# A change to a kernel

A Trainium2 kernel in raw Bass. Each change is traced through the code before it is run; then its result is given, and at the end why.

## The inputs

From the reference program:

~~~python
D_MODEL = 1024
BATCH = 1
SEQ = 256
DEPTH = 2
DEC_BATCH = 8
DEC_SEQ = 8
PAST_LEN = 1024
PAGE_SIZE = 128
N_A_LAYERS = DEPTH // 2
N_B_LAYERS = DEPTH - N_A_LAYERS
POOL_WINDOWS = (2, 4, 8, 16)
N_POOL_GROUPS = len(POOL_WINDOWS)
POOL_GROUP_DIM = D_MODEL // N_POOL_GROUPS
POOL_STATE = max(POOL_WINDOWS) - 1
N_HEADS = 16
HEAD_DIM = D_MODEL // N_HEADS
N_KV_HEADS = 4
HEADS_PER_KV = N_HEADS // N_KV_HEADS
CMP_BLOCK = 32
CMP_STRIDE = 16
CMP_HIDDEN = 2 * HEAD_DIM
SEL_BLOCK = 64
N_SEL = 16
WINDOW = 512
Q_BLOCK = 128
SEL_Q_BLOCK = 64
N_PAGED_SLOTS = 4
ROPE_THETA = 10000.0
SCALE = HEAD_DIM ** -0.5
N_GROUPS = 4
EXPERTS_PER_GROUP = 4
N_EXPERTS = N_GROUPS * EXPERTS_PER_GROUP
D_EXPERT = 512
TOP_K_INNER = 2
EPS = 1e-6
NEG = -1e30
TINY = 1e-30
BIG = 1e4
kernel_name = 'yoco_pool_nsa_hmoe_step'
~~~

The reference program's inputs, by name, type and shape:

~~~text
x_prompt: float32 [1, 256, 1024]
x_sample: float32 [8, 8, 1024]
state_pool: float32 [1, 8, 15, 1024]
cache_kv: float32 [80, 128, 4, 4, 64]
page_table: int32 [8, 8]
state_win: float32 [8, 512, 2, 4, 64]
norm_mix: float32 [2, 1024]
norm_ffn: float32 [2, 1024]
pool_w: float32 [1, 4, 256, 256]
pool_scale: float32 [1, 1024]
kv_norm: float32 [1024]
w_kv: float32 [1024, 1536]
k_norm: float32 [3, 64]
cmp_pe: float32 [2, 32, 64]
cmp_w1: float32 [2, 2048, 128]
cmp_b1: float32 [2, 128]
cmp_w2: float32 [2, 128, 64]
w_qg: float32 [1, 1024, 1072]
q_norm: float32 [1, 64]
w_o: float32 [1, 1024, 1024]
router_group: float32 [2, 1024, 4]
router_expert: float32 [2, 1024, 16]
w_gate_up: float32 [2, 16, 1024, 1024]
w_down: float32 [2, 16, 512, 1024]
~~~

## The kernel

This version passes the check below. Parts that the changes do not touch are left out, as marked.

~~~python
import math
from contextlib import ExitStack, contextmanager
import concourse.bass as bass
from concourse import mybir
F32 = mybir.dt.float32
F32R = mybir.dt.float32r
I32 = mybir.dt.int32
ALU = mybir.AluOpType
ACT = mybir.ActivationFunctionType
AX = mybir.AxisListType
P = 128
D = 1024
KD = D // P
# ... lines 14 to 33 left out
NE, NG, EPG, FE = 16, 4, 4, 512
# ... lines 35 to 76 left out
    PE = 45152
# ... lines 78 to 110 left out
        M = {}
# ... lines 112 to 121 left out
        M["ps"] = [ctx.enter_context(nc.psum_tensor(f"bank{i}", [P, 512], F32)) for i in range(8)]
# ... lines 123 to 161 left out
def const(M, name, rows=P):
    table, at, w = CONST[name]
    return M[table][0:rows, at:at + w]
def keep_streaming(nc, M, bank, n):
    for _ in range(n):
        nc.tensor.matmul(M["ps"][bank][:, 0:2 * P], const(M, "ident"), M["C"][:, 0:2 * P], start=True, stop=True)
# ... lines 168 to 239 left out
def pool_mixer(nc, I, O, M):
    A, H, XT, ps, ahead = M["A"], M["H"], M["XT"], M["ps"], M["ahead"]
# ... lines 242 to 246 left out
    S = STATE * NSEQ
    with ExitStack() as ctx:
# ... lines 249 to 256 left out
        projected, added, stored = sem("pool_projected"), sem("pool_added"), sem("pool_stored")
# ... lines 258 to 311 left out
        def _(dve):
# ... lines 313 to 328 left out
            for i, rows in enumerate(TILE_ROWS):
                for half in range(2):
# ... lines 331 to 334 left out
                    V.tensor_tensor(H[0:rows, i, cols], H[0:rows, i, cols], prod[0:rows, cols], ALU.add).then_inc(added, 1)
            dve.wait_ge(added, 2 * NT)
        @block.tensor
        def _(pe):
# ... lines 339 to 354 left out
            for i, rows in enumerate(TILE_ROWS):
                for half in range(2):
                    n = 2 * i + half
                    if n >= 4:
                        pe.wait_ge(added, n - 3)
# ... lines 360 to 375 left out
PAIRS = NE // 2
# ... lines 377 to 395 left out
def last_unit_at(layer, place):
    last = UNITS * PAIRS - 1
# ... lines 398 to 420 left out
def ffn_front(nc, I, M, R, layer):
    H, XT, ps, stat, XP = M["H"], M["XT"], M["ps"], M["stat"], R["xp"]
# ... lines 423 to 427 left out
    with ExitStack() as ctx:
# ... lines 429 to 491 left out
        def _(pe):
# ... lines 493 to 526 left out
            if layer:
                keep_streaming(nc, M, 7, 9)
# ... lines 529 to 537 left out
            if layer:
                keep_streaming(nc, M, 7, 8)
# ... lines 540 to 607 left out
def low_part(nc, dve, M, R, high, i, done):
    H, XP, stat, rows = M["H"], R["xp"], M["stat"], TILE_ROWS[i]
    if high is not None:
# ... lines 611 to 654 left out
    st.add(V.tensor_scalar(over[:, :, :], rank[:, :, :], float(CAP), None, ALU.is_ge))
    st.add(V.tensor_tensor(over[:, :, :], over[:, :, :], comb[:, :, :], ALU.mult))
    flag, count, hit = R["list"][0:1, 0:NE], R["list"][0:1, NE:2 * NE], R["route"][0:1, 0:MAXOVER * NE]
    st.add(V.tensor_scalar(flag, R["total"][0:1, :], float(CAP), None, ALU.is_gt))
    st.add(V.tensor_copy(count, flag))
    step = 1
    while step < NE:
        tmp = R["route"][0:1, MAXOVER * NE:MAXOVER * NE + NE]
        st.add(V.tensor_copy(tmp, count))
        st.add(V.tensor_tensor(count[:, step:], tmp[:, step:], tmp[:, 0:NE - step], ALU.add))
        step *= 2
    hitv = hit.rearrange("p (k e) -> p k e", k=MAXOVER)
    ranked = const(M, "experts", 1)[:, 0:MAXOVER].unsqueeze(2).broadcast_to([1, MAXOVER, NE])
    st.add(V.tensor_tensor(hitv, count.unsqueeze(1).broadcast_to([1, MAXOVER, NE]), ranked, ALU.subtract))
    st.add(V.tensor_scalar(hit, hit, 1.0, None, ALU.is_equal))
    st.add(V.tensor_tensor(hitv, hitv, flag.unsqueeze(1).broadcast_to([1, MAXOVER, NE]), ALU.mult))
    st.add(V.tensor_tensor(hitv, hitv, const(M, "experts", 1).unsqueeze(1).broadcast_to([1, MAXOVER, NE]), ALU.mult))
    ids = R["list"][0:1, 2 * NE:2 * NE + MAXOVER]
    st.add(V.tensor_reduce(ids, hitv, AX.X, ALU.add))
    st.add(V.tensor_copy(R["over"][0:1, 0:MAXOVER], ids))
    V.tensor_copy(R["over"][0:1, MAXOVER:MAXOVER + 1], count[:, NE - 1:NE]).then_inc(listed, 1)
def reach(eng, sem, value):
    if value > 0:
        eng.wait_ge(sem, value)
def moe(nc, I, O, M, R, layer):
    H, ps, XP, RW = M["H"], M["ps"], R["xp"], M["ring"]
    ident, slots = const(M, "ident"), const(M, "slots")
    unit_in, used, early_hidden = M["unit_in"], M["unit_used"], M["ahead"]
    FH = FE // 2
    NM = 2 * NT
    with ExitStack() as ctx:
        def sb(name, shape, dtype=F32):
            return ctx.enter_context(nc.sbuf_tensor(f"moe{layer}_{name}", shape, dtype))
        SG = sb("gather", [P, NT, BATCH * CAP], F32R)
        XS = piece(M, RING * 2 * D, P, KD, BATCH * CAP)
        SIL, HR = sb("silu", [P, 2, FH]), sb("hidden", [P, 2, FH])
        HT = sb("hiddenT", [P, 2, 2, P])
        ST = sb("scatter", [P, TOK], F32R)
        YP = sb("down_parts", [P, 2, 2, FE], F32R)
        WS = sb("slot_weight", [P, 2])
        sem = lambda n: new_sem(nc, M, f"moe{layer}_{n}")
        sg, gathered, xs = sem("gather_ready"), sem("rows_gathered"), sem("gatheredT_ready")
        silu, hid, hturned, ht = sem("silu_ready"), sem("hidden_ready"), sem("hidden_turned"), sem("hiddenT_ready")
        sturned, st_ready, ws = sem("scatter_turned"), sem("scatter_ready"), sem("slot_weight_ready")
        exp_in, exp_out, weighed, wchain = sem("exp_asked"), sem("exp_done"), sem("weights_ready"), sem("weights_chain")
        lowest, gT, gi = sem("later_low_ready"), M["gT"], (1, 4)[layer]
        down_half = sem("down_first_half")
        yh, yl, scattered, added = sem("down_high"), sem("down_low"), sem("scattered"), sem("added")
        ident_in = sem("ident_rounded")
        words = M["ring"][:, :, :, :].rearrange("p r a n -> p (r a n)")
        def part(at, *dims):
            n = dims[0] * dims[1]
            at += KD * TOK + Map.WQG
            return words[:, at:at + n].rearrange("p (k n) -> p k n", k=dims[0])
        GU, DN = part(0, KD, 2 * FE), part(KD * 2 * FE, NF, D)
        end = KD * 2 * FE + NF * D
        XO, SO, HO = part(end, KD, TOK), part(end + KD * TOK, NF, TOK), part(end + (KD + NF) * TOK, NF, TOK)
        x_in, w_in, turn = sem("over_x_landed"), sem("over_weights_landed"), sem("over_turn")
        o_pair, o_silu, o_hid, y_ready, y_added = (sem("over_gate_up_ready"), sem("over_silu_ready"), sem("over_hidden_ready"),
                                                   sem("over_y_ready"), sem("over_y_added"))
        DG = part(end + (KD + 2 * NF) * TOK, NT, P)
        diag, wide, normed = sem("over_scales_on_diagonal"), sem("over_scales_spread"), sem("over_x_normed")
        listed, over_done, y_stored, comb, stat = (sem("over_listed"), sem("over_done"), sem("y_stored"), R["comb_over"],
                                                   M["stat"])
        block = ctx.enter_context(nc.Block())
        def over_count(eng):
            eng.wait_ge(listed, 1)
            return eng.value_load(R["over"][0:1, MAXOVER:MAXOVER + 1], min_val=0, max_val=MAXOVER)
        def over_list(eng, n, body, before=None, behind=None):
            with eng.If(n > 0):
                if before:
                    before()
                with eng.Fori(0, MAXOVER) as k:
                    with eng.If(n > k):
                        e = eng.value_load(R["over"][0:1, bass.ds(k, 1)], min_val=0, max_val=NE - 1)
                        body(k, e)
                if behind:
                    behind()
        def landings(n):
            return 16 * (n // RING + 1)
# ... lines 735 to 741 stand in the diff
            return UNITS * (e // 2) + 4 * (e % 2) + 4
        @block.sync
        def _(sp):
            if layer == 0:
                sp.wait_ge(early_hidden.hidden, 6)
                for n in range(early_hidden.FREE + 2, RING):
                    load_unit(sp, I, M, layer, n)
                early_hidden.store(sp, M, 2, early_hidden.last.rearrange("p k n -> p (k n)"))
                for stored in early_hidden.stored[1:]:
                    sp.wait_ge(stored, 16)
                load_unit(sp, I, M, layer, early_hidden.FREE)
            for n in range(RING if layer == 0 else 0, UNITS * PAIRS):
                if layer and n in PRELOADED + EARLY:
                    continue
                reach(sp, used, n - RING + 1)
                load_unit(sp, I, M, layer, n)
            if layer == 0:
                words = RW[:, :, :, :].rearrange("p r a n -> p (r a n)")
                for c in range(3):
                    at = KD * TOK + Map.WKV + c * 4096
                    sp.wait_ge(used, last_unit_at(0, (at + 4095) // (2 * D)) + 1)
                    sp.dma_start(words[:, at:at + 4096], I["kv_columns"][c]).then_inc(M["kv_in"][c], 16)
            def load_x():
                sp.wait_ge(used, UNITS * PAIRS)
                sp.dma_start(XO[:, :, :].rearrange("p k t -> p (k t)"), M["spill"]).then_inc(x_in, 16)
            def load(k, e):
                sp.wait_ge(turn, k + 1)
                for w, src in ((GU, I["gate_up_units"]), (DN, I["down_units"])):
                    sp.dma_start(w[:, :, :].rearrange("p (u k) n -> p u (k n)", k=2),
                                 src[layer][bass.ds(e, 1)].rearrange("a u p n -> p (a u) n")).then_inc(w_in, 16)
            def over_ended():
                sp.wait_ge(over_done, 1)
            over_list(sp, over_count(sp), load, load_x, over_ended)
            if layer:
                for i, rows in enumerate(TILE_ROWS):
                    dst = O["y_prompt"][0, i * P:(i + 1) * P, :] if i < 2 else O["y_sample"].rearrange("b t d -> (b t) d")
                    sp.wait_ge(added, NM * (PAIRS - 1) + NT + i + 1)
                    sp.dma_start(dst, H[0:rows, i, :]).then_inc(y_stored, 16)
                sp.wait_ge(y_stored, 16 * NT)
        @block.tensor
        def _(pe):
            def gather(b, c):
                n = KD * b + c
                if c == 0:
                    if b:
                        pe.wait_ge(st_ready, BP * b)
                        pe.wait_ge(ws, 2 * BP * b)
                        pe.wait_ge(added, NM * (BP * b - 1))
                reach(pe, xs, n - 2)
                for part, i in ((0, 0), (1, 0), (0, 1), (1, 1), (0, 2)):
                    if c == 0 and part == 0:
                        pe.wait_ge(sg, NT * b + i + 1)
                    if n == 0 and i + part == 2:
                        pe.wait_ge(lowest, i)
# ... lines 796 to 806 stand in the diff
                    if k % 2 == 0:
                        pe.wait_ge(unit_in[n % RING], landings(n))
                    if x == 0:
                        pe.wait_ge(xs, KD * b + k + 1)
                    w = RW[:, place_of(layer, n), k % 2].rearrange("p (u g n) -> p u g n", u=2, g=2)
                    for g in range(2):
                        last = pe.matmul(ps[e % 2][g * CAP:(g + 1) * CAP, :], XS[:, k, x * CAP:(x + 1) * CAP],
# ... lines 814 to 824 stand in the diff
                for t in range(2):
                    last = pe.transpose(ps[2][:, t * P:(t + 1) * P], HR[:, e % 2, t * P:(t + 1) * P], ident)
                last.then_inc(hturned, 1)
            def turn_scatter(p):
                cols = slice((2 * p % BATCH) * CAP, (2 * p % BATCH + 2) * CAP)
                pe.wait_ge(xs, gathered_by(p))
                reach(pe, st_ready, p)
                reach(pe, ws, 2 * p)
                if p == 0:
                    pe.wait_ge(ident_in, 1)
                    pe.wait_ge(weighed, 1)
                for i, rows in enumerate(TILE_ROWS):
                    last = pe.matmul(ps[6][:, i * TURNED:i * TURNED + 2 * NE + rows], SG[0:rows, i, cols],
                                     R["parts"][0:rows, i, 0:2 * NE + rows], start=True, stop=True)
                last.then_inc(sturned, 1)
# ... lines 840 to 845 stand in the diff
                    pe.wait_ge(unit_in[(n + 1) % RING], landings(n + 1))
                    for half in range(2):
                        for c in range(2):
                            for x in range(2):
                                last = pe.matmul(ps[3 + half][x * CAP:(x + 1) * CAP, :],
                                                 HT[:, x, c, m * CAP:(m + 1) * CAP],
                                                 RW[:, place_of(layer, n + x), c, half * 512:(half + 1) * 512],
                                                 start=(m + c == 0), stop=(m + c == NF // 2))
                                if half == 1 and c == 1:
                                    last.then_inc(used, 1)
                        if half == 0 and m == NF // 2 - 1:
                            last.then_inc(down_half, 1)
            def scatter(p, m):
                t, half = step(p, m)
                rows = TILE_ROWS[t]
                if p == PAIRS - 1 and m == NT:
                    pe.wait_ge(yl, 2 * p + 2)
                if m == 0:
                    pe.wait_ge(yl, 2 * p + (2 if p < PAIRS - 1 else 1))
                    pe.wait_ge(st_ready, p + 1)
                    pe.wait_ge(xs, gathered_by(min(p + 1, PAIRS - 1)))
# ... lines 867 to 876 stand in the diff
                last.then_inc(scattered, 1)
            if layer == 0:
                early_hidden.hide(nc, pe, M, 16, 24)
# ... lines 880 to 891 stand in the diff
                scatter(PAIRS - 1, m)
            def over_expert(k, e):
                pe.wait_ge(turn, k + 1)
                pe.wait_ge(x_in, 16)
                pe.wait_ge(w_in, k * 32 + 32)
                for f in range(NF):
                    for u in range(2):
                        for c in range(KD):
                            last = pe.matmul(ps[2 * f + u][:, 0:TOK], GU[:, c, u * FE + f * P:u * FE + (f + 1) * P],
                                             XO[:, c, :], start=(c == 0), stop=(c == KD - 1))
                    last.then_inc(o_pair, 1)
                pe.wait_ge(o_hid, k * NF + NF)
                for t, rows in enumerate(TILE_ROWS):
                    for half in range(2):
                        for f in range(NF):
                            last = pe.matmul(ps[2 * t + half][0:rows, :], HO[:, f, t * P:t * P + rows],
                                             DN[:, f, half * 512:(half + 1) * 512], start=(f == 0), stop=(f == NF - 1))
                        last.then_inc(y_ready, 1)
            def spread_scales():
                pe.wait_ge(diag, NT)
                for i, rows in enumerate(TILE_ROWS):
                    last = pe.matmul(ps[7][:, i * P:i * P + rows], const(M, "ones", rows), DG[0:rows, i, 0:rows],
                                     start=True, stop=True)
# ... lines 915 to 921 stand in the diff
            def copy_gathered(b):
                for c in range(KD):
                    n = KD * b + c
                    act.wait_ge(gathered, n + 1)
                    if c == 0 and b:
                        act.wait_ge(used, gate_up_used(BATCH * b - 1))
                    A.activation(XS[:, c, :], ps[5 + n % 3][:, 0:BATCH * CAP], ACT.Copy, scale=gT[:, gi, c:c + 1]).then_inc(xs, 1)
            def silu_of(e):
                act.wait_ge(used, gate_up_used(e))
                reach(act, hid, e - 1)
                act.activation(SIL[:, e % 2, :], ps[e % 2][:, 0:FH], ACT.Silu).then_inc(silu, 1)
            def copy_hidden(e):
                act.wait_ge(hturned, e + 1)
                if e >= 2:
                    act.wait_ge(used, UNITS * (e // 2))
                A.copy(HT[:, e % 2].rearrange("p t s -> p (t s)"), ps[2][:, 0:2 * P]).then_inc(ht, 1)
            def copy_scatter(p):
                act.wait_ge(sturned, p + 1)
                reach(act, scattered, NM * p)
                turns = ps[6][:, 0:2 * TURNED].rearrange("p (i n) -> p i n", i=2)[:, :, 2 * NE:]
                A.copy(ST[:, 0:SEQ].rearrange("p (i n) -> p i n", i=2), turns)
                A.copy(ST[:, SEQ:TOK], ps[6][:, 2 * TURNED + 2 * NE:2 * TURNED + 2 * NE + NEWTOK]).then_inc(st_ready, 1)
            def down_high(p):
                act.wait_ge(down_half, p + 1)
                act.wait_ge(ws, 2 * p + 2)
                reach(act, scattered, NM * p)
                for half in range(2):
                    if half:
                        act.wait_ge(used, UNITS * (p + 1))
                    A.activation(YP[:, half, 0, :], ps[3 + half][:, :], ACT.Copy, scale=WS[:, p % 2:p % 2 + 1])\
                        .then_inc(yh, 1)
            T = router_tables(R)
            act.wait_ge(exp_in, 1)
            act.activation(T["gsub"], T["gsub"], ACT.Exp).then_inc(exp_out, 1)
            act.wait_ge(exp_in, 2)
            act.activation(T["diff"], T["diff"], ACT.Exp).then_inc(exp_out, 1)
            if layer == 0:
                for m in range(4, 6):
                    early_hidden.copy(nc, act, M, m, early_hidden.last[:, m - 4])
            for p in range(PAIRS):
                if p % BP == 0:
                    copy_gathered(p // BP)
                silu_of(2 * p)
                silu_of(2 * p + 1)
                copy_hidden(2 * p)
                copy_hidden(2 * p + 1)
                copy_scatter(p)
                down_high(p)
            def over_expert(k, e):
                for f in range(NF):
                    act.wait_ge(o_pair, k * NF + (f + 1))
                    act.activation(SO[:, f, :], ps[2 * f][:, 0:TOK], ACT.Silu).then_inc(o_silu, 1)
            over_list(act, over_count(act), over_expert)
        @block.vector
        def _(dve):
            V = nc.vector
            def build_gather(b, i):
                if i == 0:
                    reach(dve, sturned, BP * b)
                V.tensor_tensor(SG[:, i, :].rearrange("p (r k) -> p r k", r=BATCH),
                                slots.unsqueeze(1).broadcast_to([P, BATCH, CAP]),
                                R["rank"][:, i, BATCH * b:BATCH * (b + 1)].unsqueeze(2).broadcast_to([P, BATCH, CAP]),
                                ALU.is_equal).then_inc(sg, 1)
            def hidden_of(e):
                dve.wait_ge(silu, e + 1)
                reach(dve, hturned, e - 1)
                V.tensor_tensor(HR[:, e % 2, :], SIL[:, e % 2, :], ps[e % 2][:, FH:], ALU.mult).then_inc(hid, 1)
            def slot_weights(p):
                dve.wait_ge(sturned, p + 1)
                reach(dve, yl, 2 * (p - 1))
                dve.wait_ge(st_ready, p + 1)
                for x in range(2):
                    r = slice(x * CAP, (x + 1) * CAP)
                    mine = ps[6][r, 0:NT * TURNED].rearrange("p (i n) -> p i n", i=NT)[:, :, 4 * p + 2 * x:4 * p + 2 * x + 2]
                    V.tensor_reduce(WS[r, p % 2:p % 2 + 1], mine, AX.XY, ALU.add).then_inc(ws, 1)
            def down_low(p):
                for half in range(2):
                    dve.wait_ge(yh, 2 * p + half + 1)
                    V.scalar_tensor_tensor(YP[:, half, 1, :], ps[3 + half][:, :], WS[:, p % 2:p % 2 + 1],
                                           YP[:, half, 0, :].bitcast(F32), ALU.mult, ALU.subtract).then_inc(yl, 1)
            def add_sums(p, lo, hi):
                for m in range(lo, hi):
                    t, half = step(p, m)
                    rows = TILE_ROWS[t]
                    dve.wait_ge(scattered, NM * p + m + 1)
                    hv = H[0:rows, t, half * 512:(half + 1) * 512]
                    V.tensor_tensor(hv, scatter_bank(p, m)[0:rows, :], hv, ALU.add).then_inc(added, 1)
            build_gather(0, 0)
            for i in range(1, NT):
                build_gather(0, i)
                low_part(nc, dve, M, R, None, i, lowest)
            V.tensor_copy(R["parts"][:, :, 2 * NE:], ident.unsqueeze(1).broadcast_to([P, NT, P])).then_inc(ident_in, 1)
# ... lines 1014 to 1024 stand in the diff
                        build_gather((p + 1) // BP, i)
                down_low(p)
            def over_expert(k, e):
                for f in range(NF):
                    dve.wait_ge(o_silu, k * NF + (f + 1))
                    nc.vector.tensor_tensor(HO[:, f, :], ps[2 * f + 1][:, 0:TOK], SO[:, f, :], ALU.mult).then_inc(o_hid, 1)
                for t, rows in enumerate(TILE_ROWS):
                    for half in range(2):
                        dve.wait_ge(y_ready, k * (2 * NT) + (2 * t + half + 1))
                        hv = H[0:rows, t, half * 512:(half + 1) * 512]
                        c = comb[0:rows, t, bass.ds(e, 1)]
                        nc.vector.scalar_tensor_tensor(hv, ps[2 * t + half][0:rows, :], c, hv, ALU.mult, ALU.add)\
                            .then_inc(y_added, 1)
                dve.wait_ge(y_added, k * (2 * NT) + 2 * NT)
                nc.vector.memset(SO[0:1, 0, 0:1], 0.0).then_inc(turn, 1)
            def first_turn():
                for i, rows in enumerate(TILE_ROWS):
                    nc.vector.tensor_scalar(DG[0:rows, i, :], ident[0:rows, :], stat[0:rows, 12 + i:13 + i], None, ALU.mult)\
                        .then_inc(diag, 1)
                dve.wait_ge(wide, 1)
                dve.wait_ge(x_in, 16)
                for k in range(KD):
                    nc.vector.scalar_tensor_tensor(XO[:, k, :], XO[:, k, :], gT[:, gi, k:k + 1], ps[7][:, 0:TOK], ALU.mult,
                                                   ALU.mult).then_inc(normed, 1)
                dve.wait_ge(normed, KD)
                nc.vector.memset(SO[0:1, 0, 0:1], 0.0).then_inc(turn, 1)
            n = over_count(dve)
            add_sums(PAIRS - 1, 0, NM)
            dve.wait_ge(added, NM * PAIRS)
            def last_turn():
                nc.vector.memset(SO[0:1, 0, 0:1], 0.0).then_inc(over_done, 1)
            over_list(dve, n, over_expert, first_turn, last_turn)
def view(M, at, *dims):
    n = 1
    for d in dims:
        n *= d
    names = "abcd"[:len(dims)]
    if at < Map.UPPER:
        assert at + n <= Map.UPPER
        v = M["arena"][:, KD * TOK + at:KD * TOK + at + n]
    else:
        v = M["A"][:, at - Map.UPPER:at - Map.UPPER + n]
    if len(dims) == 1:
        return v
    return v.rearrange(f"p ({' '.join(names)}) -> p {' '.join(names)}", **dict(zip(names, dims)))
def stage_attention(nc, I, O, M):
    M["weights_in"] = M["kv_in"] + [new_sem(nc, M, f"projection_weights_landed{c}") for c in range(2)]
    M["rows_stored"] = new_sem(nc, M, "projection_rows_stored")
    M["cmp_weights_in"], M["cmp_rows_in"] = new_sem(nc, M, "compression_weights_landed"), new_sem(nc, M, "chunk_rows_landed")
    M["cmp_small_in"] = new_sem(nc, M, "compression_small_landed")
    M["raw_in"] = [new_sem(nc, M, f"raw_pages_landed{s}") for s in range(2)]
    M["sequence_in"] = [new_sem(nc, M, f"sequence_landed{s}") for s in range(2)]
    M["gained"], M["rooted"] = new_sem(nc, M, "head_gains_entered"), new_sem(nc, M, "head_roots_ready")
    M["roped"] = new_sem(nc, M, "rows_roped")
    project(nc, I, O, M)
    prompt = PromptHeads(nc, M)
    samples(nc, I, O, M, prompt)
    attend_prompt(nc, I, M, prompt)
def head_batches(M, i):
    HEADS, QR = view(M, Map.HEADS, NT, 24, HD), view(M, Map.QROPE, NT, NH, HD)
    KV4, WN2 = view(M, Map.KVROWS, NT, 4, NKV * HD), view(M, Map.WINROWS, NT, 2, NKV * HD)
    rows, r = TILE_ROWS[i], slice(0, TILE_ROWS[i])
    if i < NT - 1:
        to = [view(M, at, 2, HPG, SEQ)[:, :, :, i * P:(i + 1) * P] for at in (Map.QNT, Map.QRT)]
        keys = view(M, Map.KTP, 4, SEQ)[:, :, i * P:(i + 1) * P]
    else:
        to = [view(M, at, 2, HPG, NEWTOK) for at in (Map.QSN, Map.QSR)]
        keys = view(M, Map.KTN, 4, NEWTOK)
    batches = []
    for src, at, dst in ((HEADS, 8, to[0]), (QR, 0, to[1])):
        for j in range(2):
            first = at + 2 * HPG * j
            batches.append(([src[r, i, first + 2 * h:first + 2 * h + 2, :].rearrange("p g d -> p (g d)") for h in range(HPG)],
                            rows, dst[:, j]))
    batches.append(([src[:, j * P:(j + 1) * P] for src in (KV4[r, i, 2], WN2[r, i, 0]) for j in range(2)], rows, keys))
    return batches
def rotate_heads(nc, dve, st, M, i, gained, roped):
    V, stat, r = nc.vector, M["stat"], slice(0, TILE_ROWS[i])
    rows, KW = TILE_ROWS[i], NKV * HD
    cos = const(M, "cos").rearrange("p (i d) -> p i d", i=NT)
# ... lines 1105 to 1127 left out
def project(nc, I, O, M):
    XT, XT2, ps, stat = M["XT"], view(M, Map.XT2, KD, TOK), M["ps"], M["stat"]
# ... lines 1130 to 1140 left out
    orders = [range(NC)] * (NT - 1) + [(1, 2, 0, 3, 4, 5)]
# ... lines 1142 to 1147 left out
    with ExitStack() as ctx:
# ... lines 1149 to 1193 left out
        def _(pe):
# ... lines 1195 to 1250 left out
            keep_streaming(nc, M, 7, 4)
# ... lines 1252 to 1350 left out
    W, S = view(M, Map.SEL[s] + NPAGE * 512, 4 * WIN), view(M, Map.SEL[s], NPAGE, 512)
# ... lines 1352 to 1375 left out
        self.nc, self.ps = nc, M["ps"]
# ... lines 1377 to 1425 left out
def samples(nc, I, O, M, prompt):
    ps, OT = M["ps"], sample_rows_out(M)
# ... lines 1428 to 1463 left out
    with ExitStack() as ctx:
# ... lines 1465 to 1567 left out
        def _(pe):
# ... lines 1569 to 1753 left out
            keep_streaming(nc, M, 7, 4)
# ... lines 1755 to 1764 left out
            for i in ROUNDS[1:]:
# ... lines 1766 to 1773 left out
                if i == ROUNDS[-1]:
                    keep_streaming(nc, M, 7, 5)
# ... lines 1776 to 2112 left out
def attend_prompt(nc, I, M, prompt):
    ps, OT, OTS, H, gates = M["ps"], view(M, Map.OTP, KD, SEQ), sample_rows_out(M), M["H"], M["gates"]
# ... lines 2115 to 2127 left out
    with ExitStack() as ctx:
# ... lines 2129 to 2132 left out
        product, shifted, added = sem("out_product_ready"), sem("out_product_shifted"), sem("out_product_added")
# ... lines 2134 to 2143 left out
        def _(pe):
# ... lines 2145 to 2185 left out
            for u in range(NP + 1):
# ... lines 2187 to 2193 left out
                if 9 <= u < 13:
                    if u == 9:
                        pe.wait_ge(out, NP)
                        pe.wait_ge(added, 2)
                    project(first, 0, 2 * u - 18, 3)
                    project(first, 0, 2 * u - 17, 3)
                if u >= 13:
                    if u == 13:
                        pe.wait_ge(added, 3)
# ... lines 2203 to 2218 left out
            keep_streaming(nc, M, 4, 4)
# ... lines 2220 to 2238 left out
        def _(dve):
# ... lines 2240 to 2258 left out
            def add(src, tile, rows, half):
                hv = H[0:rows, tile, half * 512:(half + 1) * 512]
                V.tensor_tensor(hv, src, hv, ALU.add).then_inc(added, 1)
# ... lines 2262 to 2347 left out
def kernel(**inputs):
# ... lines 2349 to 2370 left out
    for name in ("gate_up", "down"):
# ... lines 2372 to 2379 left out
    feed, I, O = {}, {}, {}
# ... lines 2381 to 2383 left out
        I[name] = nc.dram_tensor(f"in_{name}", a.shape, mybir.dt.from_np(a.dtype), kind="ExternalInput").ap()
# ... lines 2385 to 2389 left out
~~~

## The check

Each version is built for the chip and then run in the instruction-level simulator with its race detector on. The run must end, and the outputs must be finite and agree with the reference within bounds. A version can fail by a data race, a semaphore race, a deadlock, NaN or inf, wrong values, a read of memory that it has not written, or a refusal by the build. The simulator fills memory that was never written with NaN and refuses most reads of bytes that still belong to an earlier tile.

## Change 1, to the kernel above

~~~diff
--- before.py
+++ after.py
@@ -735,7 +735,7 @@
         def gathered_by(p):
             return KD * (p // BP + 1)
         def scatter_bank(p, m):
-            return ps[((5, 7, 5, 7, 5, 7), (5, 7, 0, 1, 5, 7))[p == PAIRS - 1][m]]
+            return ps[((3, 4, 0, 5, 7, 1), (5, 7, 0, 1, 2, 6))[p == PAIRS - 1][m]]
         def step(p, m):
             return divmod(m, 2) if p < PAIRS - 1 else (m % NT, m // NT)
         def gate_up_used(e):
@@ -796,11 +796,13 @@
                     last = pe.matmul(ps[5 + n % 3][:, 0:BATCH * CAP], XP[:, part, i, c * P:(c + 1) * P],
                                      SG[:, i, :], start=(part + i == 0), stop=(i == 2))
                 last.then_inc(gathered, 1)
-            def gate_up(e, following=None):
+            def gate_up(e):
                 b, x = e // BATCH, e % BATCH
                 reach(pe, hid, e - 1)
+                if e >= 4:
+                    pe.wait_ge(added, NM * (e // 2 - 2) + (NM if e % 2 else 3))
                 if x == 0:
-                    for c in range(2):
+                    for c in range(KD):
                         gather(b, c)
                 for k in range(KD):
                     n = gate_up_used(e) - 4 + k // 2
@@ -814,11 +816,6 @@
                                          w[:, :, g, :], start=(k == 0), stop=(k == KD - 1))
                     if k % 2:
                         last.then_inc(used, 1)
-                    if following is not None and k % 4 == 0:
-                        for m in range(2):
-                            scatter(following, k // 2 + m)
-                    if x == 0 and k + 2 < KD:
-                        gather(b, k + 2)
             def turn_hidden(e):
                 pe.wait_ge(hid, e + 1)
                 reach(pe, ht, e)
@@ -840,6 +837,8 @@
             def down(p):
                 pe.wait_ge(ht, 2 * p + 2)
                 reach(pe, yl, 2 * p)
+                if p:
+                    pe.wait_ge(added, NM * (p - 1) + 2)
                 for m in range(NF // 2):
                     n = UNITS * p + KD + 2 * m
                     pe.wait_ge(unit_in[n % RING], landings(n))
@@ -867,10 +866,6 @@
                     reach(pe, added, NM * p)
                     if p == PAIRS - 1:
                         pe.wait_ge(hid, NE)
-                if p < PAIRS - 1 and m >= 2:
-                    pe.wait_ge(added, NM * p + m - 1)
-                if p == PAIRS - 1 and m >= 4:
-                    pe.wait_ge(added, NM * p + m - 3)
                 for part in range(2):
                     last = pe.matmul(scatter_bank(p, m)[0:rows, :], ST[:, t * P:t * P + rows],
                                      YP[:, half, part, :], start=(part == 0), stop=(part == 1))
@@ -880,12 +875,15 @@
                 pe.wait_ge(early_hidden.copied, 6)
             for p in range(PAIRS):
                 gate_up(2 * p)
-                gate_up(2 * p + 1, p - 1 if p else None)
+                gate_up(2 * p + 1)
                 turn_hidden(2 * p)
                 if p:
-                    scatter(p - 1, 4)
-                    scatter(p - 1, 5)
+                    for m in range(4):
+                        scatter(p - 1, m)
                 turn_hidden(2 * p + 1)
+                if p:
+                    for m in range(4, NM):
+                        scatter(p - 1, m)
                 turn_scatter(p)
                 down(p)
             for m in range(NM):
@@ -915,7 +913,7 @@
                 last.then_inc(wide, 1)
             over_list(pe, over_count(pe), over_expert, spread_scales)
             if layer == 0:
-                keep_streaming(nc, M, 2, 3)
+                keep_streaming(nc, M, 3, 3)
         @block.scalar
         def _(act):
             A = nc.scalar
@@ -1014,11 +1012,9 @@
             router_weights(nc, dve, M, R, exp_in, exp_out, weighed, listed, wchain)
             for p in range(PAIRS):
                 hidden_of(2 * p)
-                if p:
-                    add_sums(p - 1, 0, 4)
                 hidden_of(2 * p + 1)
                 if p:
-                    add_sums(p - 1, 4, NM)
+                    add_sums(p - 1, 0, NM)
                 slot_weights(p)
                 if (p + 1) % BP == 0 and p + 1 < PAIRS:
                     for i in range(NT):
~~~

### Trace

1. The diff by hunk.
   - `scatter_bank`: (5,7,5,7,5,7) becomes (3,4,0,5,7,1) for pairs 0..6, and (5,7,0,1,5,7) becomes (5,7,0,1,2,6) for the last pair.
   - `gate_up`: loses `following`, gains a wait on `added` for e >= 4, and issues all KD gathers before the k loop.
   - k loop: the interleaved scatters and gathers are gone.
   - `down`: gains `added >= NM*(p-1)+2`.
   - `scatter`: loses both waits on `added` for m >= 2 and m >= 4.
   - PE loop: scatters 0..3 of p-1 follow `turn_hidden(2p)`, and 4..5 follow `turn_hidden(2p+1)`.
   - `keep_streaming`: bank 2 becomes bank 3.
   - Vector: both hidden products come first, then all six sums of p-1.

2. Values. NT=3, so NM=6. NE=16, so PAIRS=8. Each `gate_up` raises `used` by 4 and `down` by 4, which agrees with `gate_up_used` if UNITS=12. Other bank users are gate_up 0/1, hidden transposes 2, down 3/4, scatter transposes 6 and gathers 5,6,7.

3. Do banks 3 and 4 in scatter(p-1,0..1) collide with readers of down(p-1)? For a middle trip p=3, scatter(2,0) waits `yl >= 2*2+2` = 6, so both halves of down_low(2) are finished. Each of these followed `yh`, so the ScalarE reads are finished too. In the other direction, down(3) writes 3 and 4 after `added >= 6*2+2` = 14, which is sums (2,0) and (2,1). At p=1 the value is 2. At p=7 it is 38, which is 6*6+2. Both directions are ordered.

4. Bank 0 in scatter(p-1,2): gate_up(2p) filled it, and its readers are silu(2p) and hidden(2p). The preceding `turn_hidden(2p)` waits `hid >= 2p+1`, and the product had waited for `silu`. The next writer is gate_up(2p+2), where e//2-2 = p-1, so it waits 6(p-1)+3, exactly sum (p-1,2). The first case is e=4 with value 3. No scatter precedes e=2.

5. Bank 1 in scatter(p-1,5): `turn_hidden(2p+1)` now precedes it and waits `hid >= 2p+2`. The next writer, gate_up(2p+3), waits 6(p-1)+6, so at e=5 the value is 6. That is sum (0,5).

6. Banks 5 and 7 in scatter(p-1,3..4) against gathers. Scatter m=0 waits `xs >= gathered_by(min(p, 7))`, so every gather issued up to iteration p has been copied out. Can gather(b,0) overwrite sums still being read? It is issued in iteration p=BP*b and waits `added >= 6(p-1)`, all sums through pair p-2. Scatters of p-1 come later in the PE stream. Bank 6 is covered by `st_ready >= BP*b` and `ws >= 2*BP*b`. Between gathers, `reach(pe, xs, n-2)` frees the bank used three gathers earlier.

7. Moving gathers 2..7 ahead of k=0: do they need anything produced by gate_up? XS is overwritten by `copy_gathered`, which waits `used >= gate_up_used(BATCH*b-1)`, and those matmuls precede the gathers on PE. For b=0 there is no such wait. Gather 3 needs `xs >= 1`. ScalarE reaches `copy_gathered(0)` after the two exp steps, which Vector feeds from `router_weights`, itself not dependent on the matmuls of gate_up in printed code. SG for b was built after `sturned >= BP*b`. The k loop keeps `xs >= KD*b+k+1`.

8. Removed waits inside a scatter: the six banks 3,4,0,5,7,1 are distinct, so nothing within one pair is reused. Cross-pair reuse was covered in steps 3 to 6, and scatter m=0 also waits `added >= NM*p` for its own p. That wait also orders the H read-modify-write of consecutive pairs, since the Vector sum waits for `scattered` from a matmul issued after it.

9. Last pair, banks 5,7,0,1,2,6. m=0 waits `added >= 42` and `hid >= 16`: this clears 5, 7, 0 and 1 of pair 6's sums and the hidden reads. Bank 2 holds transposes of expert 15, read by `copy_hidden(15)`, and down(7) waited `ht >= 16`. Bank 6 is read by `copy_scatter(7)`, cleared by `st_ready >= 8`, and by `slot_weights(7)`. The scatter does not name `ws`, but `yl >= 15` follows `yh >= 15`, which ScalarE issues after `ws >= 16`. All six are distinct, so the dropped m >= 4 wait is not needed.

10. Deadlock in the new order, middle trip p. PE: gate_up(2p), gate_up(2p+1), turn, scatter 0..3, turn, scatter 4..5, turn_scatter, down. Vector: hidden 2p, hidden 2p+1, sums of p-1, slot weights. The second hidden product needs `silu` and `hturned >= 2p`, the latter from iteration p-1. It no longer waits behind sums, so PE's `turn_hidden(2p+1)` can proceed. Its `ht >= 2p+1` comes from `copy_hidden(2p)`, which ScalarE reaches after two silus. The six sums need only scatters already issued before `turn_scatter(p)`. `slot_weights(p)` then needs `sturned` and `st_ready`, and `copy_scatter(p)` needs `scattered >= 6p`, issued earlier. down(p)'s new wait is met by sums ahead of slot_weights. gate_up(2p)'s wait concerns sums from Vector's iteration p-1. No cycle forms.

11. ST and YP lifetime: `copy_scatter(p)` and `down_high(p)` both wait `scattered >= 6p`, after which no scatter of p-1 reads them. The later scatter position does not alter this.

12. Accumulation flags: every scatter, gate_up, down and gather group opens with start at its first matmul. The Trainium skill's PSUM page says a first_mm clears the bank in the written quadrants. Could a new scatter land inside an open group? Gate_up(2p+1) is closed before scatters start, down comes after, and no group in banks 3, 4, 0, 1, 5 or 7 is open then. The x halves of down begin on different CAP partitions, as before.

13. `keep_streaming` on bank 3: bank 2 now carries sum (7,4), which Vector may still be reading, and the change leaves it. Bank 3's last readers, down_high(7) and down_low(7), finished before scatter(7,3), which waits `yl >= 16`. On the overflow path, `over_expert` results use banks 0..5, including both 2 and 3, and PE waits for no `y_added` before streaming. The relation is identical for either bank: results 3 and 4 of six, both before the last product. Whether that path runs depends on routing counts not printed, so this leaves a small residue. `spread_scales` in bank 7 waits `diag`, issued after `added >= 48`.

14. Intermediate values of `added` come from one in-order engine with one increment per sum, so 6q+3 or 6q+2 cannot be met by another producer. Final stores still wait for 42+NT+i+1, matching the unchanged last-pair `step`.

15. The riskiest new access is scatter(p-1,2) into bank 0 while Vector and ScalarE work on gate_up results. It is closed by `pe.wait_ge(hid, e + 1)` in front, and by `pe.wait_ge(added, NM * (e // 2 - 2) + (NM if e % 2 else 3))` behind. No fault was found, so the forecast is a pass, with residual doubt on the overflow path.

Verdict before the run: it passes the check (chance of passing: 90 in 100).

### Result

The version passed the check. It also gave the right result on a Trainium2 chip.

## Why change 1 passed

A near version failed with a data race:

~~~text
PsumBankConflict: PSUM bank conflict (core 0): DVE READ(bank2) and the earlier PE WRITE(bank2) both use PSUM bank 2, partitions 0-31, and nothing orders them: the earlier instruction is PE instruction #812 and engine DVE is only synchronized with PE instructions through #807.
Prior Instruction I-2185 :  PE Matmult out=[dt.float32@bank2_set:[[512, 128], [1, 256]]] in=[dt.float32@constants_set:[[488, 128], [1, 256]], dt.float32@constants_set:[[488, 128], [1, 128]]] start_tensor_calc=True stop_tensor_calc=True tile_size=(128, 128) tile_position=(0, 0) 
[cut]
~~~

From that version to this one:

~~~diff
--- before.py
+++ after.py
@@ -914,5 +914,5 @@
             over_list(pe, over_count(pe), over_expert, spread_scales)
             if layer == 0:
-                keep_streaming(nc, M, 2, 3)
+                keep_streaming(nc, M, 3, 3)
         @block.scalar
         def _(act):
~~~

The easiest place to break was the end of layer 0's matmul queue. In the last pair, `scatter_bank` now gives bank 2 to m=4, so Vector reads it after `scattered` reaches 6*7+4+1 = 47. PE waits for no `added` afterwards, and on the path with no overflow only the wait for `listed` in `over_count(pe)` stands between the scatters and `keep_streaming`; it orders none of the last sums, and the filler matmuls carry no wait.

The near version kept `keep_streaming(nc, M, 2, 3)`. Its message shows that filler: a PE write to bank 2, 256 columns, both inputs from the constants, unordered with a DVE read. The read is likely sum (7,4), since the message does not print the DVE instruction.

With `keep_streaming(nc, M, 3, 3)` the target is bank 3, on that path last read by `down_high(7)` and `down_low(7)`. Scatter(7,3) had waited for `yl` at 2*7+2 = 16, and each `yl` step follows `yh`, so both readers are done. Before the change bank 2 was safe on the path with no overflow: its last reader there was `copy_hidden(15)`, closed by `pe.wait_ge(ht, 2 * p + 2)` in `down(7)`.

The deciding rule is the message's: two engines on one PSUM bank and quadrant must be ordered. The Trainium skill's PSUM page states the same rule for the chip.

The trace in hindsight. The forecast was right. Step 13 decided it: it saw that bank 2 carries sum (7,4) with Vector possibly still reading, and closed bank 3 by `yl >= 16`. Steps 3 to 6 and 9 give the waits that close the other moved scatter banks, and their counts (14, 38, 6(p-1)+3, 42) recount correctly. Step 7 rests partly on `router_weights`, whose body is mostly left out; the pass settles that this start does not hang. Step 13's doubt stays open: if an expert overflows in layer 0, the filler on bank 3 may meet Vector's read of a result there. The output does not show that this path was taken, and the kernel before the change had the same gap on bank 2.

To carry over. When a change moves results to other PSUM banks, check also the filler matmuls that write a fixed bank without a wait. Their bank needs its last reader closed by a wait that PE has already passed.
